# A change to a kernel

A Trainium2 kernel in raw Bass for eight cores. Each change is traced through the code before it is run; then its result is given, and at the end why.

## The reference

~~~python
import jax, jax.numpy as jnp
from jax import lax
import numpy as np
D_MODEL = 1024
BATCH = 16
SEQ = 2048
DEPTH = 2
N_MIXERS = 2
N_HGRN_LAYERS = (DEPTH + N_MIXERS - 1) // N_MIXERS
N_CONV_LAYERS = DEPTH // N_MIXERS
MEM_LEN = 256
HGRN_HEADS = 8
HGRN_DIM = D_MODEL // HGRN_HEADS
HGRN_CHUNK = 64
CONV_WIDTH = 31
XATTN_HEADS = 4
XATTN_DIM = D_MODEL // XATTN_HEADS
D_FF = 2816
RMS_EPS = 1e-6
LN_EPS = 1e-5
kernel_name = "hgrn2_conformer_conv_interleaved_macaron_memxattn"
def rms_norm(x, g):
    xf = x.astype(jnp.float32)
    y = xf * lax.rsqrt(jnp.mean(xf * xf, axis=-1, keepdims=True) + RMS_EPS)
    return (y * g.astype(jnp.float32)).astype(x.dtype)
def layer_norm(x, g, b):
    xf = x.astype(jnp.float32)
    mu = jnp.mean(xf, axis=-1, keepdims=True)
    var = jnp.mean(jnp.square(xf - mu), axis=-1, keepdims=True)
    y = (xf - mu) * lax.rsqrt(var + LN_EPS)
    return (y * g.astype(jnp.float32) + b.astype(jnp.float32)).astype(x.dtype)
def swiglu_ffn(h, w_in, w_out):
    gate, up = jnp.split(h @ w_in, 2, axis=-1)
    return (jax.nn.silu(gate) * up) @ w_out
def hgrn2_mixer(h, w_in, head_norm, w_out, lb):
    B, S, D = h.shape
    n_chunks = S // HGRN_CHUNK
    f32 = jnp.float32
    q, f, i, g = jnp.split(h @ w_in, 4, axis=-1)
    q = jax.nn.silu(q.astype(f32))
    ff = f.astype(f32)
    lbf = lb.astype(f32)
    log_forget = jnp.log(lbf + (1.0 - lbf) * jax.nn.sigmoid(ff))
    k = (1.0 - lbf) * jax.nn.sigmoid(-ff)
    v = i.astype(f32)
    def to_chunks(t):
        return t.reshape(B, n_chunks, HGRN_CHUNK, HGRN_HEADS, HGRN_DIM).transpose(1, 0, 3, 2, 4)
    causal = jnp.tril(jnp.ones((HGRN_CHUNK, HGRN_CHUNK), dtype=bool))
    def chunk_step(state, inp):
        qb, kb, vb, gb = inp
        G = jnp.cumsum(gb, axis=2)
        o_inter = jnp.einsum('bhtk,bhkv->bhtv', qb * jnp.exp(G), state)
        diff = G[:, :, :, None, :] - G[:, :, None, :, :]
        decay = jnp.exp(jnp.where(causal[None, None, :, :, None], diff, -jnp.inf))
        scores = jnp.einsum('bhtk,bhsk,bhtsk->bhts', qb, kb, decay)
        o_intra = jnp.einsum('bhts,bhsv->bhtv', scores, vb)
        G_last = G[:, :, -1:, :]
        k_dec = kb * jnp.exp(G_last - G)
        new_state = state * jnp.exp(G_last[:, :, 0, :, None]) + jnp.einsum('bhsk,bhsv->bhkv', k_dec, vb)
        return new_state, o_inter + o_intra
    state0 = jnp.zeros((B, HGRN_HEADS, HGRN_DIM, HGRN_DIM), f32)
    _, o = lax.scan(chunk_step, state0, (to_chunks(q), to_chunks(k), to_chunks(v), to_chunks(log_forget)))
    o = o.transpose(1, 0, 3, 2, 4).reshape(B, S, HGRN_HEADS, HGRN_DIM).astype(h.dtype)
    o = rms_norm(o, head_norm.reshape(HGRN_HEADS, HGRN_DIM)).reshape(B, S, D)
    o = o * jax.nn.silu(g)
    return o @ w_out
def conformer_conv_mixer(h, w_in, b_in, dw, dw_b, ln_g, ln_b, w_out, b_out):
    D = h.shape[-1]
    a, gate = jnp.split(h @ w_in + b_in, 2, axis=-1)
    u = a * jax.nn.sigmoid(gate)
    u = lax.conv_general_dilated(
        u, dw.astype(u.dtype)[:, None, :], window_strides=(1,),
        padding=[(CONV_WIDTH - 1, 0)],
        dimension_numbers=('NWC', 'WIO', 'NWC'), feature_group_count=D) + dw_b
    u = jax.nn.silu(layer_norm(u, ln_g, ln_b))
    return u @ w_out + b_out
def memory_cross_attention(h, mem_n, wq, wkv, wo):
    B, S, D = h.shape
    q = (h @ wq).reshape(B, S, XATTN_HEADS, XATTN_DIM)
    k, v = jnp.split(mem_n @ wkv, 2, axis=-1)
    k = k.reshape(B, MEM_LEN, XATTN_HEADS, XATTN_DIM)
    v = v.reshape(B, MEM_LEN, XATTN_HEADS, XATTN_DIM)
    s = jnp.einsum('bshd,bmhd->bhsm', q, k).astype(jnp.float32) * (XATTN_DIM ** -0.5)
    p = jax.nn.softmax(s, axis=-1).astype(v.dtype)
    o = jnp.einsum('bhsm,bmhd->bshd', p, v).reshape(B, S, D)
    return o @ wo
def setup_inputs(seed: int = 0) -> dict:
    key = jax.random.key(seed)
    ks = iter(jax.random.split(key, 40))
    D, F, L = D_MODEL, D_FF, DEPTH
    nA, nB = N_HGRN_LAYERS, N_CONV_LAYERS
    def w(shape, fan_in):
        return jax.random.normal(next(ks), shape, jnp.float32) * (fan_in ** -0.5)
    def gain(shape):
        return 1.0 + 0.02 * jax.random.normal(next(ks), shape, jnp.float32)
    def bias(shape):
        return 0.02 * jax.random.normal(next(ks), shape, jnp.float32)
    return {
        "x": jax.random.normal(next(ks), (BATCH, SEQ, D), jnp.float32),
        "mem": jax.random.normal(next(ks), (BATCH, MEM_LEN, D), jnp.float32),
        "ffn1_norm": gain((L, D)),
        "ffn1_w_in": w((L, D, 2 * F), D),
        "ffn1_w_out": w((L, F, D), F),
        "mix_norm": gain((L, D)),
        "hgrn_w_in": w((nA, D, 4 * D), D),
        "hgrn_head_norm": gain((nA, D)),
        "hgrn_w_out": w((nA, D, D), D),
        "hgrn_lb_logits": 0.1 * jax.random.normal(next(ks), (nA + 1, D), jnp.float32),
        "conv_w_in": w((nB, D, 2 * D), D),
        "conv_b_in": bias((nB, 2 * D)),
        "conv_dw": w((nB, CONV_WIDTH, D), CONV_WIDTH),
        "conv_dw_b": bias((nB, D)),
        "conv_ln_g": gain((nB, D)),
        "conv_ln_b": bias((nB, D)),
        "conv_w_out": w((nB, D, D), D),
        "conv_b_out": bias((nB, D)),
        "xattn_norm": gain((L, D)),
        "xattn_wq": w((L, D, D), D),
        "xattn_wkv": w((L, D, 2 * D), D),
        "xattn_wo": w((L, D, D), D),
        "ffn2_norm": gain((L, D)),
        "ffn2_w_in": w((L, D, 2 * F), D),
        "ffn2_w_out": w((L, F, D), F),
        "mem_norm": gain((D,)),
        "final_norm": gain((D,)),
    }
def reference(x, mem, ffn1_norm, ffn1_w_in, ffn1_w_out, mix_norm,
              hgrn_w_in, hgrn_head_norm, hgrn_w_out, hgrn_lb_logits,
              conv_w_in, conv_b_in, conv_dw, conv_dw_b, conv_ln_g, conv_ln_b, conv_w_out, conv_b_out,
              xattn_norm, xattn_wq, xattn_wkv, xattn_wo,
              ffn2_norm, ffn2_w_in, ffn2_w_out, mem_norm, final_norm):
    mem_n = rms_norm(mem, mem_norm)
    lower_bounds = jnp.cumsum(jax.nn.softmax(hgrn_lb_logits.astype(jnp.float32), axis=0), axis=0)
    h = x
    for layer in range(DEPTH):
        h = h + 0.5 * swiglu_ffn(rms_norm(h, ffn1_norm[layer]), ffn1_w_in[layer], ffn1_w_out[layer])
        hn = rms_norm(h, mix_norm[layer])
        j = layer // N_MIXERS
        if layer % N_MIXERS == 0:
            mixed = hgrn2_mixer(hn, hgrn_w_in[j], hgrn_head_norm[j], hgrn_w_out[j], lower_bounds[j])
        else:
            mixed = conformer_conv_mixer(hn, conv_w_in[j], conv_b_in[j], conv_dw[j], conv_dw_b[j],
                                         conv_ln_g[j], conv_ln_b[j], conv_w_out[j], conv_b_out[j])
        h = h + mixed.astype(h.dtype)
        h = h + memory_cross_attention(rms_norm(h, xattn_norm[layer]), mem_n,
                                       xattn_wq[layer], xattn_wkv[layer], xattn_wo[layer])
        h = h + 0.5 * swiglu_ffn(rms_norm(h, ffn2_norm[layer]), ffn2_w_in[layer], ffn2_w_out[layer])
    return rms_norm(h, final_norm)
~~~

## The kernel

This version passes the check below. Parts that the changes do not touch are left out, as marked.

~~~python
import numpy as np
import concourse.bass as bass
import concourse.mybir as mybir
from concourse.bass_utils import run_bass_kernel_spmd
F32 = mybir.dt.float32
BF16 = mybir.dt.bfloat16
AF = mybir.ActivationFunctionType
ALU = mybir.AluOpType
D = 1024
KC = 8
FF = 2816
FC = 22
# ... lines 13 to 16 left out
RMS_EPS = 1e-6
# ... lines 18 to 38 left out
    def matmul(self, out, lhsT, rhs, start, stop):
        k = 4.0 if rhs.dtype == F32 else 1.0
        self._set(max(60.0, k * cols(rhs) * 0.4167 + 4), 230.0)
    def transpose(self, out, in_, identity):
        k = 4.0 if in_.dtype == F32 else 1.0
        self._set(max(60.0, k * in_.shape[0] * 0.4167 + 8), 230.0)
    def activation(self, out, in_, func, bias=0.0, scale=1.0, accum_out=None):
        p = sum(0.0 if type(a) in (int, float) else 93.0 for a in (bias, scale))
        q = 0.0 if accum_out is None else 190.0
        self._set(90 + p + q + 0.833 * cols(in_), 180.0, TABLES.get(func, 0))
    def _dve(self, n, rate, fixed=160.0):
        self._set(fixed + n * rate, 90.0)
    def tensor_tensor(self, out, in0, in1, op):
        self._dve(cols(out), 0.52 if narrow(out, in0, in1) else 1.04)
    def scalar_tensor_tensor(self, out, in0, scalar, in1, op0, op1):
        self._dve(cols(out), 1.04, 120.0 if cols(out) <= 128 else 160.0)
    def tensor_scalar(self, out, in0, scalar1, scalar2, op0, op1=None):
        two = 0.5 if onchip(out, in0) else 1.0
        self._dve(cols(out), 1.04 * two * (0.5 if narrow(out, in0) else 1.0))
    def tensor_copy(self, out, in_):
        two = 0.5 if onchip(out, in_) else 1.0
        self._dve(cols(out), 1.04 * two * (0.5 if narrow(out, in_) else 1.0))
    def reciprocal(self, out, in_):
        self._dve(cols(out), 6.25)
    def tensor_tensor_scan(self, out, data0, data1, initial, op0, op1):
        self._dve(cols(out), 2.12)
    def tensor_reduce(self, out, in_, op, axis):
        self._dve(cols(in_), 1.04)
    def memset(self, ap, value):
        self._dve(cols(ap), 0.52)
    def affine_select(self, out, in_, pattern, compare_op, fill, base, channel_multiplier):
        self._dve(cols(out), 1.04)
    def dma_start(self, out, in_, allow_slow_non_contiguous=False):
        n = out.shape[0] * cols(out)
        self._set(60.0, 2000.0 + n * 4 / 230.0)
# ... lines 74 to 106 left out
class Prog:
# ... lines 108 to 125 left out
    def op(self, eng, fn, reads=(), writes=(), dma=False):
        idx = len(self.ops)
        deps = set()
        for k in reads:
            w = self.last_w.get(k)
            if w is not None:
                deps.add(w)
        for k in writes:
            w = self.last_w.get(k)
            if w is not None:
                deps.add(w)
            deps.update(self.readers.get(k, ()))
        for k in reads:
            self.readers.setdefault(k, []).append(idx)
        for k in writes:
            self.last_w[k] = idx
            self.readers[k] = []
        deps.discard(idx)
        m = self.meter
        fn(m)
        busy, late = m.busy, m.late
        if dma and eng == "pool":
            busy = 900.0
        elif eng == "pool":
            busy *= 2.0
        self.ops.append(dict(eng=eng, fn=fn, deps=deps, dma=dma, signal=False, busy=busy, late=late, table=m.table))
        return idx
# ... lines 153 to 156 left out
        after = [[] for _ in range(n)]
# ... lines 158 to 160 left out
        at = [0.0] * n
# ... lines 162 to 217 left out
    def emit(self, sems, dma_sems):
# ... lines 219 to 228 left out
        half = len(dma_sems) // 2
        slot_rr = {"sp": 0, "pool": 0}
        for e in ENGS:
            for o in per_eng[e]:
                if o["dma"]:
# ... lines 234 to 237 left out
                    o["sem"] = ("dma", s)
# ... lines 239 to 243 left out
        def semobj(s):
            return dma_sems[s[1]] if s[0] == "dma" else sems[s[1]]
# ... lines 246 to 277 left out
class ABuf:
# ... lines 279 to 289 left out
    def keys(self, lo=0, hi=None):
        hi = self.n if hi is None else hi
        b0 = self.off + lo * self.esz
        b1 = self.off + hi * self.esz
        return [("pg", i) for i in range(b0 // PG, (b1 - 1) // PG + 1)]
# ... lines 295 to 302 left out
    def take(self, n, dtype):
        esz = 4 if dtype == F32 else 2
        nb = (n * esz + PG - 1) // PG * PG
        assert self.off + nb <= self.nbytes, ("arena overflow", self.off, nb, self.nbytes)
        b = ABuf(self.arena, self.off, n, dtype)
        self.off += nb
        return b
def build(T=2048, NSEQ=2, stages=None, dump=None):
    NT = T // 128
    NB = T // 512
    ALL = ["ffn1_0", "mix_0", "xattn_0", "ffn2_0", "ffn1_1", "mix_1", "xattn_1", "ffn2_1", "final"]
    stages = ALL if stages is None else stages
    nc = bass.Bass("TRN2", target_bir_lowering=False)
    def din(name, shape):
        return nc.dram_tensor(name, list(shape), F32, kind="ExternalInput").ap()
# ... lines 318 to 325 left out
    hg_wout_d = din("hgrn_w_out", [1, D, D])
# ... lines 327 to 335 left out
    xa_norm_d = din("xattn_norm", [2, D])
    xa_wq_d = din("xattn_wq", [2, D, D])
    xa_wkv_d = din("xattn_wkv", [2, D, 2 * D])
    xa_wo_d = din("xattn_wo", [2, D, D])
    mem_norm_d = din("mem_norm", [D])
    fin_norm_d = din("final_norm", [D])
# ... lines 342 to 348 stand in the diff
        def sb(name, shape, dt):
            return es.enter_context(nc.sbuf_tensor(name, list(shape), dt))
        h = sb("h", [128, NT, D], F32)
# ... lines 352 to 358 stand in the diff
        onesf = sb("onesf", [128, 128], F32)
        maskT = sb("maskT", [128, 128], BF16)
        rmask = sb("rmask", [128, 512], F32)
        stat = sb("stat", [128, 3, 32], F32)
# ... lines 363 to 371 stand in the diff
        block = es.enter_context(nc.Block())
        P = Prog()
        CV = Carver(arena, ARENA_B)
        CV.base = HNT_B
        hnT_buf = ABuf(arena, 0, KC * T, BF16)
        hnT = hnT_buf.ap.rearrange("p (c t) -> p c t", t=T)
        memt_buf = ABuf(arena, ARENA_B - 8192, 2 * D, F32)
# ... lines 379 to 385 stand in the diff
            return ps[:, b, :]
        def psb16(b):
            return ps[:, b, :].bitcast(BF16)
        for blk in range(NB):
            P.op("sp", lambda e, blk=blk: e.dma_start(out=h[:, blk * 4:(blk + 1) * 4, :], in_=x_d[0, blk * 512:(blk + 1) * 512, :].rearrange("(t p) d -> p t d", p=128)),
                 writes=[("h", blk * 4 + i) for i in range(4)], dma=True)
        P.op("pool", lambda e: e.memset(identf[:], 0.0), writes=["identf"])
        P.op("pool", lambda e: e.affine_select(out=identf[:], in_=identf[:], pattern=[[-1, 128]], compare_op=ALU.not_equal, fill=1.0, base=0, channel_multiplier=1), reads=["identf"], writes=["identf"])
        P.op("pool", lambda e: e.tensor_copy(out=ident[:], in_=identf[:]), reads=["identf"], writes=["ident"])
        P.op("pool", lambda e: e.memset(onesf[:], 1.0), writes=["onesf"])
        P.op("pool", lambda e: e.tensor_copy(out=ones[:], in_=onesf[:]), reads=["onesf"], writes=["ones"])
        P.op("pool", lambda e: e.affine_select(out=onesf[:], in_=onesf[:], pattern=[[1, 128]], compare_op=ALU.is_ge, fill=0.0, base=0, channel_multiplier=-1), reads=["onesf"], writes=["onesf"])
# ... lines 398 to 405 stand in the diff
        load_vec(V_L1, hg_lb_d[1])
        load_vec(V_HN, hg_hn_d[0])
        load_vec(V_BA, cv_bin_d[0, 0:D])
        load_vec(V_BG, cv_bin_d[0, D:2 * D])
        load_vec(V_DWB, cv_dwb_d[0])
        load_vec(V_LNG, cv_lng_d[0])
        load_vec(V_LNB, cv_lnb_d[0])
# ... lines 413 to 419 stand in the diff
            P.op("pe", lambda e, c=c: e.transpose(out=ps[:, b0, c * 32:c * 32 + CW], in_=dwtok[:, c * 128:(c + 1) * 128], identity=identf[0:CW, 0:CW]), reads=dwtok_buf.keys() + ["identf"], writes=psk(b0))
        P.op("dve", lambda e: e.tensor_copy(out=dwT[:], in_=ps[:, b0, 0:256].rearrange("p (c j) -> p c j", j=32)[:, :, 0:CW]), reads=psk(b0), writes=["dwT"])
        def load_gain(slot, src):
# ... lines 423 to 430 stand in the diff
        def begin_norm(gain_src):
            g = gslot[0] % 2
            gslot[0] += 1
            load_gain(g, gain_src)
            return g
        def block_rstd(blk):
# ... lines 437 to 439 left out
            P.op("act", lambda e: e.activation(out=stat[:, 1, c0:c0 + 4], in_=stat[:, 0, c0:c0 + 4], func=AF.Sqrt, bias=RMS_EPS, scale=1.0 / D), reads=[("ss", c) for c in range(c0, c0 + 4)], writes=[("sd", blk)])
            P.op("dve", lambda e: e.reciprocal(out=stat[:, 2, c0:c0 + 4], in_=stat[:, 1, c0:c0 + 4]), reads=[("sd", blk)], writes=[("rstd", blk)])
        def norm_block(blk, g, skip_rstd=False):
            if not skip_rstd:
                block_rstd(blk)
            for tt in range(blk * 4, blk * 4 + 4):
                s = tt % 2
                P.op("dve", lambda e, tt=tt, s=s: e.scalar_tensor_tensor(out=hn_tok[:, s, :], in0=h[:, tt, :], scalar=stat[:, 2, tt:tt + 1], in1=gB[:, g, :], op0=ALU.mult, op1=ALU.mult),
                     reads=[("h", tt), ("rstd", blk), ("gB", g)], writes=[("hn_tok", s)])
                b = P.bank()
                for c in range(KC):
                    P.op("pe", lambda e, c=c, s=s, b=b: e.transpose(out=psb16(b)[:, c * 128:(c + 1) * 128], in_=hn_tok[:, s, c * 128:(c + 1) * 128], identity=ident[:]),
                         reads=[("hn_tok", s), "ident"], writes=psk(b))
                eng = "act" if tt % 2 == 0 else "dve"
                if eng == "act":
                    fn = lambda e, tt=tt, b=b: e.activation(out=hnT[:, :, tt * 128:(tt + 1) * 128], in_=psb16(b).rearrange("p (c t) -> p c t", t=128), func=AF.Copy)
                else:
                    fn = lambda e, tt=tt, b=b: e.tensor_copy(out=hnT[:, :, tt * 128:(tt + 1) * 128], in_=psb16(b).rearrange("p (c t) -> p c t", t=128))
                P.op(eng, fn, reads=psk(b), writes=[k for c in range(KC) for k in hnT_buf.keys(c * T + tt * 128, c * T + (tt + 1) * 128)])
        fin_stage = [ABuf(arena, ARENA_B - 16384 + i * 4096, D, F32) for i in range(2)]
        fin_i = [0]
        def final_block(blk, g, sq_i):
            block_rstd(blk)
            for tt in range(blk * 4, blk * 4 + 4):
                fs = fin_stage[fin_i[0] % 2]
                fin_i[0] += 1
                P.op("dve", lambda e, tt=tt, fs=fs: e.scalar_tensor_tensor(out=fs.ap, in0=h[:, tt, :], scalar=stat[:, 2, tt:tt + 1], in1=gB[:, g, :], op0=ALU.mult, op1=ALU.mult),
                     reads=[("h", tt), ("rstd", blk), ("gB", g)], writes=fs.keys())
                P.op("sp", lambda e, tt=tt, fs=fs: e.dma_start(out=y_d[sq_i, tt * 128:(tt + 1) * 128, :], in_=fs.ap), reads=fs.keys(), writes=[("y", sq_i, tt)], dma=True)
# ... lines 469 to 473 left out
        def wload(dst_ap, src_ap, wkeys):
            P.op("pool", lambda e: e.dma_start(out=dst_ap, in_=src_ap), writes=wkeys, dma=True)
        def add_to_h(tt, half, b):
            P.op("dve", lambda e: e.tensor_tensor(out=h[:, tt, half * 512:(half + 1) * 512], in0=psb(b), in1=h[:, tt, half * 512:(half + 1) * 512], op=ALU.add),
                 reads=psk(b) + [("h", tt)], writes=[("h", tt)])
        def emit_ffn(which, layer, hook):
# ... lines 480 to 482 left out
            NS = 3
            wi = [CV.take(KC * 512, BF16) for _ in range(NS)]
            wo = [CV.take(2 * D, BF16) for _ in range(NS)]
# ... lines 486 to 513 left out
            def outproj(g, blk, a):
# ... lines 515 to 517 left out
                for t4 in range(4):
                    tt = blk * 4 + t4
                    for half in range(2):
                        bo = P.bank()
# ... lines 522 to 540 left out
        def emit_xattn(layer, hook):
# ... lines 542 to 546 left out
            wo = CV.take(KC * D, BF16)
# ... lines 548 to 647 left out
        def emit_conv(hook):
# ... lines 649 to 727 left out
            def normalize_chunk(c):
                n = c % 2
                P.op("dve", lambda e: e.tensor_tensor(out=nrm[n].ap, in0=u2v[:, c, :], in1=meanB.ap, op=ALU.subtract), reads=u2.keys(c * 512, (c + 1) * 512) + meanB.keys(), writes=nrm[n].keys())
                P.op("dve", lambda e: e.tensor_tensor(out=nrm[n].ap, in0=nrm[n].ap, in1=rstdB.ap, op=ALU.mult), reads=nrm[n].keys() + rstdB.keys(), writes=nrm[n].keys())
                P.op("dve", lambda e: e.tensor_scalar(out=nrm[n].ap, in0=nrm[n].ap, scalar1=vecs[:, V_LNG, c:c + 1], scalar2=vecs[:, V_LNB, c:c + 1], op0=ALU.mult, op1=ALU.add),
                     reads=nrm[n].keys() + [("vec", V_LNG), ("vec", V_LNB)], writes=nrm[n].keys())
                P.op("act", lambda e: e.activation(out=yTv[:, c, :], in_=nrm[n].ap, func=AF.Silu), reads=nrm[n].keys(), writes=yT.keys(c * 512, (c + 1) * 512))
            for blk in range(NB):
                bs = P.bank(pin=True)
                bq = P.bank(pin=True)
                pend_stats = [None]
                for c in range(KC):
                    d, dgv = next_dg[0]
                    if not (blk == NB - 1 and c == KC - 1):
# ... lines 742 to 748 left out
                    if pend_out[0] is not None:
                        normalize_chunk(c)
                    P.op("dve", lambda e, b=b, c=c: e.tensor_scalar(out=u2v[:, c, :], in0=psb(b), scalar1=vecs[:, V_DWB, c:c + 1], scalar2=None, op0=ALU.add), reads=psk(b) + [("vec", V_DWB)], writes=u2.keys(c * 512, (c + 1) * 512))
                    P.op("act", lambda e, c=c, d=d: e.activation(out=u2b[d].ap, in_=u2v[:, c, :], func=AF.Copy), reads=u2.keys(c * 512, (c + 1) * 512), writes=u2b[d].keys())
                    P.op("act", lambda e, c=c, d=d: e.activation(out=sq[d].ap, in_=u2v[:, c, :], func=AF.Square), reads=u2.keys(c * 512, (c + 1) * 512), writes=sq[d].keys())
                    if pend_out[0] is not None and c == KC - 1:
                        conv_outproj(pend_out[0])
                        pend_out[0] = None
                    def stats_mm(bs=bs, bq=bq, c=c, d=d):
                        P.op("pe", lambda e: e.matmul(psb(bs), lhsT=ones[:], rhs=u2b[d].ap, start=(c == 0), stop=(c == KC - 1)), reads=u2b[d].keys() + ["ones"], writes=psk(bs))
                        P.op("pe", lambda e: e.matmul(psb(bq), lhsT=ones[:], rhs=sq[d].ap, start=(c == 0), stop=(c == KC - 1)), reads=sq[d].keys() + ["ones"], writes=psk(bq))
                    if pend_stats[0] is not None:
# ... lines 761 to 763 left out
                P.op("act", lambda e, bs=bs: e.activation(out=meanB.ap, in_=psb(bs), func=AF.Copy, scale=1.0 / D), reads=psk(bs), writes=meanB.keys())
                P.op("dve", lambda e: e.tensor_tensor(out=tmpB.ap, in0=meanB.ap, in1=meanB.ap, op=ALU.mult), reads=meanB.keys(), writes=tmpB.keys())
                P.op("dve", lambda e, bq=bq: e.scalar_tensor_tensor(out=tmpB.ap, in0=psb(bq), scalar=1.0 / D, in1=tmpB.ap, op0=ALU.mult, op1=ALU.subtract), reads=psk(bq) + tmpB.keys(), writes=tmpB.keys())
                P.unpin(bs)
                P.unpin(bq)
                P.op("act", lambda e: e.activation(out=tmpB.ap, in_=tmpB.ap, func=AF.Sqrt, bias=LN_EPS), reads=tmpB.keys(), writes=tmpB.keys())
                P.op("dve", lambda e: e.reciprocal(out=rstdB.ap, in_=tmpB.ap), reads=tmpB.keys(), writes=rstdB.keys())
                pend_out[0] = blk
            if hasattr(hook, "pre"):
                for blk in range(NB - 1):
                    hook.pre(blk)
            for c in range(KC):
                normalize_chunk(c)
            conv_outproj(pend_out[0])
            if hasattr(hook, "pre"):
                hook.pre(NB - 1)
            for blk in range(NB):
# ... lines 781 to 961 stand in the diff
                gslot[0] += 1
                load_gain(g, mem_norm_d)
                P.op("sp", lambda e, sq_i=sq_i: e.dma_start(out=memt[:], in_=mem_d[sq_i].rearrange("(t p) d -> p t d", p=128)), writes=memt_buf.keys(), dma=True)
                for mt in range(2):
                    norm_stats(memt[:, mt, :], 16 + mt, memt_buf.keys())
                P.op("act", lambda e: e.activation(out=stat[:, 1, 16:18], in_=stat[:, 0, 16:18], func=AF.Sqrt, bias=RMS_EPS, scale=1.0 / D), reads=[("ss", 16), ("ss", 17)], writes=[("sd", "m")])
                P.op("dve", lambda e: e.reciprocal(out=stat[:, 2, 16:18], in_=stat[:, 1, 16:18]), reads=[("sd", "m")], writes=[("rstd", "m")])
                for mt in range(2):
                    s = mt % 2
                    P.op("dve", lambda e, mt=mt, s=s, g=g: e.scalar_tensor_tensor(out=hn_tok[:, s, :], in0=memt[:, mt, :], scalar=stat[:, 2, 16 + mt:17 + mt], in1=gB[:, g, :], op0=ALU.mult, op1=ALU.mult),
                         reads=memt_buf.keys() + [("rstd", "m"), ("gB", g)], writes=[("hn_tok", s)])
                    b = P.bank()
                    for c in range(KC):
                        P.op("pe", lambda e, c=c, s=s, b=b: e.transpose(out=psb16(b)[:, c * 128:(c + 1) * 128], in_=hn_tok[:, s, c * 128:(c + 1) * 128], identity=ident[:]),
                             reads=[("hn_tok", s), "ident"], writes=psk(b))
                    P.op("dve", lambda e, mt=mt, b=b: e.tensor_copy(out=memnT[:, :, mt * 128:(mt + 1) * 128], in_=psb16(b).rearrange("p (c t) -> p c t", t=128)), reads=psk(b), writes=["memnT"])
# ... lines 978 to 988 left out
            def store_block(blk, sq_i=sq_i):
                for tt in range(blk * 4, blk * 4 + 4):
                    P.op("sp", lambda e, tt=tt: e.dma_start(out=y_d[sq_i, tt * 128:(tt + 1) * 128, :], in_=h[:, tt, :]), reads=[("h", tt)], writes=[("y", sq_i, tt)], dma=True)
            def load_x_block(sq, blk):
                P.op("sp", lambda e: e.dma_start(out=h[:, blk * 4:(blk + 1) * 4, :], in_=x_d[sq, blk * 512:(blk + 1) * 512, :].rearrange("(t p) d -> p t d", p=128)),
                     writes=[("h", blk * 4 + i) for i in range(4)], dma=True)
# ... lines 995 to 1005 left out
            if not seq_stages:
                hk = tail_hook_factory()
                for blk in range(NB):
                    hk(blk)
            else:
                g0 = begin_norm(seq_stages[0][0])
                for blk in range(NB):
                    norm_block(blk, g0)
                for i, (gsrc, emit_fn) in enumerate(seq_stages):
# ... lines 1015 to 1047 left out
def kernel(**inputs):
    arrs = {k: np.ascontiguousarray(np.asarray(inputs[k], dtype=np.float32)) for k in _IN_NAMES}
    B, T, _ = arrs["x"].shape
# ... lines 1051 to 1060 left out
~~~

## The check

Each version is built for the chip and then run in the instruction-level simulator with its race detector on. The run must end, and the outputs must be finite and agree with the reference within bounds. A version can fail by a data race, a semaphore race, a deadlock, NaN or inf, wrong values, a read of memory that it has not written, or a refusal by the build. The simulator fills memory that was never written with NaN and refuses most reads of bytes that still belong to an earlier tile.

## Change 1, to the kernel above

~~~diff
--- before.py
+++ after.py
@@ -342,7 +342,7 @@
     y_d = nc.dram_tensor("y", [NSEQ, T, D], F32, kind="ExternalOutput").ap()
     dbg_d = nc.dram_tensor("dbg", [128, 8, 512], F32, kind="ExternalOutput").ap() if dump is not None else None
     HNT_B = KC * T * 2
-    ARENA_B = HNT_B + 84 * 1024
+    ARENA_B = HNT_B + 87 * 1024
     from contextlib import ExitStack
     es = ExitStack()
     with es:
@@ -352,7 +352,7 @@
         arena = sb("arena", [128, ARENA_B // 4], F32)
         gB = sb("gB", [128, 2, D], F32)
         hn_tok = sb("hn_tok", [128, 2, D], BF16)
-        junk = sb("junk", [128, 2, D], BF16)
+        junk = sb("junk", [128, D], BF16)
         ident = sb("ident", [128, 128], BF16)
         identf = sb("identf", [128, 128], F32)
         ones = sb("ones", [128, 128], BF16)
@@ -363,9 +363,7 @@
         vecs = sb("vecs", [128, 16, 8], F32)
         dwT = sb("dwT", [128, KC, CW], F32)
         memnT = sb("memnT", [128, KC, MEM], BF16)
-        stf = sb("stf", [128, 128], F32)
-        stb = sb("stb", [128, 128], BF16)
-        sttmp = sb("sttmp", [128, 128], F32)
+        eg = sb("eg", [128, 3, 4], F32)
         ps = es.enter_context(nc.psum_tensor("ps", [128, 8, 512], F32))
         sems = {e: es.enter_context(nc.semaphore("s_" + e)) for e in ENGS}
         dma_sems = [es.enter_context(nc.semaphore("dq%d" % i)) for i in range(24)]
@@ -379,7 +377,7 @@
         memt = memt_buf.ap.rearrange("p (t d) -> p t d", d=D)
         dwtok_buf = ABuf(arena, ARENA_B - 8192 - 4096, D, F32)
         dwtok = dwtok_buf.ap[0:CW, :]
-        V_LB, V_OML, V_NOML, V_HN, V_BA, V_BG, V_DWB, V_LNG, V_LNB, V_L0, V_L1 = range(11)
+        V_LB, V_OML, V_NOML, V_HN, V_BA, V_BG, V_DWB, V_LNG, V_LNB, V_L0, V_L1, V_BT, V_NH, V_LC = range(14)
         def psk(b):
             return [("ps", b)]
         def psb(b):
@@ -398,8 +396,6 @@
         P.op("pool", lambda e: e.tensor_copy(out=maskT[:], in_=onesf[:]), reads=["onesf"], writes=["maskT"])
         P.op("pool", lambda e: e.memset(rmask[:], 1.0), writes=["rmask"])
         P.op("pool", lambda e: e.memset(rmask[:].rearrange("p (c t) -> p c t", t=128)[:, :, 0:1], 0.0), reads=["rmask"], writes=["rmask"])
-        P.op("pool", lambda e: e.memset(stf[:], 0.0), writes=["stf"])
-        P.op("pool", lambda e: e.memset(stb[:], 0.0), writes=["stb"])
         def load_vec(slot, src):
             P.op("sp", lambda e: e.dma_start(out=vecs[:, slot, :], in_=src.rearrange("(c p) -> p c", p=128), allow_slow_non_contiguous=True), writes=[("vec", slot)], dma=True)
         load_vec(V_L0, hg_lb_d[0])
@@ -413,7 +409,9 @@
         P.op("dve", lambda e: e.tensor_tensor(out=vecs[:, V_LB, :], in0=vecs[:, V_L0, :], in1=vecs[:, V_L1, :], op=ALU.subtract), reads=[("vec", V_L0), ("vec", V_L1)], writes=[("vec", V_LB)])
         P.op("act", lambda e: e.activation(out=vecs[:, V_LB, :], in_=vecs[:, V_LB, :], func=AF.Sigmoid), reads=[("vec", V_LB)], writes=[("vec", V_LB)])
         P.op("dve", lambda e: e.tensor_scalar(out=vecs[:, V_OML, :], in0=vecs[:, V_LB, :], scalar1=-1.0, scalar2=1.0, op0=ALU.mult, op1=ALU.add), reads=[("vec", V_LB)], writes=[("vec", V_OML)])
-        P.op("dve", lambda e: e.tensor_scalar(out=vecs[:, V_NOML, :], in0=vecs[:, V_LB, :], scalar1=1.0, scalar2=-1.0, op0=ALU.mult, op1=ALU.add), reads=[("vec", V_LB)], writes=[("vec", V_NOML)])
+        P.op("dve", lambda e: e.tensor_scalar(out=vecs[:, V_NH, :], in0=vecs[:, V_OML, :], scalar1=-0.5, scalar2=None, op0=ALU.mult), reads=[("vec", V_OML)], writes=[("vec", V_NH)])
+        P.op("dve", lambda e: e.tensor_tensor(out=vecs[:, V_BT, :], in0=vecs[:, V_LB, :], in1=vecs[:, V_NH, :], op=ALU.subtract), reads=[("vec", V_LB), ("vec", V_NH)], writes=[("vec", V_BT)])
+        P.op("act", lambda e: e.activation(out=vecs[:, V_LC, :], in_=vecs[:, V_OML, :], func=AF.Ln, scale=0.5), reads=[("vec", V_OML)], writes=[("vec", V_LC)])
         P.op("sp", lambda e: e.dma_start(out=dwtok[:], in_=cv_dw_d[0]), writes=dwtok_buf.keys(), dma=True)
         b0 = P.bank()
         for c in range(KC):
@@ -423,8 +421,7 @@
             P.op("sp", lambda e: e.dma_start(out=gB[:, slot, :], in_=src.partition_broadcast(128)), writes=[("gB", slot)], dma=True)
         gslot = [0]
         def norm_stats(src_tile_ap, col, rkeys):
-            js = col % 2
-            P.op("act", lambda e: e.activation(out=junk[:, js, :], in_=src_tile_ap, func=AF.Square, accum_out=stat[:, 0, col:col + 1]), reads=rkeys, writes=[("ss", col), ("junk", js)])
+            P.op("act", lambda e: e.activation(out=junk[:], in_=src_tile_ap, func=AF.Square, accum_out=stat[:, 0, col:col + 1]), reads=rkeys, writes=[("ss", col), "junk"])
         def norm_rstd(n):
             P.op("act", lambda e: e.activation(out=stat[:, 1, 0:n], in_=stat[:, 0, 0:n], func=AF.Sqrt, bias=RMS_EPS, scale=1.0 / D), reads=[("ss", c) for c in range(n)], writes=["sd"])
             P.op("dve", lambda e: e.reciprocal(out=stat[:, 2, 0:n], in_=stat[:, 1, 0:n]), reads=["sd"], writes=["rstd"])
@@ -781,181 +778,165 @@
                 hook(blk)
         def emit_hgrn(hook):
             CV.reset()
+            GH = 4
+            NWO = 5
             wi = [CV.take(KC * 512, BF16) for _ in range(2)]
-            wo = [CV.take(D, BF16) for _ in range(3)]
-            NSL = 2
-            SQ = [CV.take(512, F32) for _ in range(NSL)]
-            SG = [CV.take(512, F32) for _ in range(NSL)]
-            A = [CV.take(512, F32) for _ in range(NSL)]
-            Bf = [CV.take(512, F32) for _ in range(NSL)]
-            Cf = [CV.take(512, F32) for _ in range(NSL)]
-            qs = [CV.take(512, BF16) for _ in range(NSL)]
-            gs = [CV.take(512, BF16) for _ in range(NSL)]
-            qg = [CV.take(512, BF16) for _ in range(NSL)]
-            kg = [CV.take(512, BF16) for _ in range(NSL)]
-            vt = [CV.take(512, BF16) for _ in range(NSL)]
-            scT = [CV.take(512, BF16) for _ in range(NSL)]
-            kgt = [CV.take(512, BF16) for _ in range(NSL)]
-            dSe = [CV.take(512, F32) for _ in range(NSL)]
-            stF = [CV.take(512, F32) for _ in range(NSL)]
-            stB = [CV.take(512, BF16) for _ in range(NSL)]
+            wo = [CV.take(D, BF16) for _ in range(NWO)]
+            ogT = [[CV.take(512, BF16) for _ in range(NB)] for _ in range(GH)]
+            SQ = [CV.take(512, F32) for _ in range(2)]
+            A = [CV.take(512, F32) for _ in range(2)]
+            Bf = [CV.take(512, F32) for _ in range(2)]
+            Cf = [CV.take(512, F32) for _ in range(2)]
+            gs = [CV.take(512, BF16) for _ in range(3)]
+            qg = [CV.take(512, BF16) for _ in range(3)]
+            vt = [CV.take(512, BF16) for _ in range(3)]
+            kg = [CV.take(512, BF16) for _ in range(2)]
+            kgt = [CV.take(512, BF16) for _ in range(2)]
+            scT = [CV.take(512, BF16) for _ in range(2)]
+            U = [CV.take(512, F32) for _ in range(2)]
+            Sb = [CV.take(512, BF16) for _ in range(2)]
             sqo = [CV.take(512, BF16) for _ in range(2)]
-            rsB = [CV.take(512, F32) for _ in range(2)]
-            og = [CV.take(512, F32) for _ in range(2)]
-            ogT = [CV.take(512, BF16) for _ in range(2)]
+            rs = [CV.take(512, F32) for _ in range(2)]
             def load_head(hd):
                 s = hd % 2
                 v = wi[s].ap.rearrange("p (a k n) -> p a k n", a=4, n=128)
-                for a in range(4):
+                for a in (1, 0, 3, 2):
                     wload(v[:, a], hg_win_d[0][:, a * D + hd * 128:a * D + (hd + 1) * 128].rearrange("(k p) n -> p k n", p=128), wi[s].keys(a * KC * 128, (a + 1) * KC * 128))
-                wload(wo[hd % 3].ap, hg_wout_d[0][hd * 128:(hd + 1) * 128, :], wo[hd % 3].keys())
-            def proj(hd, blk, u):
+            def load_out(hd):
+                wload(wo[hd % NWO].ap, hg_wout_d[0][hd * 128:(hd + 1) * 128, :], wo[hd % NWO].keys())
+            def quad(buf):
+                return buf.ap.rearrange("p (t n) -> p t n", n=128)
+            def proj(i):
+                hd, blk = units[i]
                 s = hd % 2
+                t, u = i % 2, i % 3
                 v = wi[s].ap.rearrange("p (a k n) -> p a k n", a=4, n=128)
-                lbc = vecs[:, V_LB, hd:hd + 1]
-                omlc = vecs[:, V_OML, hd:hd + 1]
-                nomlc = vecs[:, V_NOML, hd:hd + 1]
                 def grp(a):
                     bb = P.bank()
                     for k in range(KC):
-                        P.op("pe", lambda e, bb=bb, a=a, k=k: e.matmul(psb(bb), lhsT=v[:, a, k, :], rhs=hnT[:, k, blk * 512:(blk + 1) * 512], start=(k == 0), stop=(k == KC - 1)),
+                        P.op("pe", lambda e, k=k: e.matmul(psb(bb), lhsT=v[:, a, k, :], rhs=hnT[:, k, blk * 512:(blk + 1) * 512], start=(k == 0), stop=(k == KC - 1)),
                              reads=wi[s].keys(a * KC * 128, (a + 1) * KC * 128) + hnT_keys(blk), writes=psk(bb))
                     return bb
                 bf = grp(1)
+                P.op("act", lambda e: e.activation(out=A[t].ap, in_=psb(bf), func=AF.Tanh, scale=-0.5), reads=psk(bf), writes=A[t].keys())
+                yield
                 bq = grp(0)
+                P.op("act", lambda e: e.activation(out=SQ[t].ap, in_=psb(bq), func=AF.Silu), reads=psk(bq), writes=SQ[t].keys())
                 bgt = grp(3)
-                P.op("act", lambda e: e.activation(out=A[u].ap, in_=psb(bf), func=AF.Sigmoid), reads=psk(bf), writes=A[u].keys())
-                P.op("act", lambda e: e.activation(out=SQ[u].ap, in_=psb(bq), func=AF.Sigmoid), reads=psk(bq), writes=SQ[u].keys())
-                P.op("act", lambda e: e.activation(out=SG[u].ap, in_=psb(bgt), func=AF.Sigmoid), reads=psk(bgt), writes=SG[u].keys())
-                P.op("act", lambda e: e.activation(out=Bf[u].ap, in_=A[u].ap, func=AF.Ln, scale=omlc, bias=lbc), reads=A[u].keys() + [("vec", V_LB), ("vec", V_OML)], writes=Bf[u].keys())
-                P.op("dve", lambda e: e.tensor_tensor(out=SQ[u].ap, in0=psb(bq), in1=SQ[u].ap, op=ALU.mult), reads=psk(bq) + SQ[u].keys(), writes=SQ[u].keys())
-                P.op("dve", lambda e: e.tensor_tensor(out=gs[u].ap, in0=psb(bgt), in1=SG[u].ap, op=ALU.mult), reads=psk(bgt) + SG[u].keys(), writes=gs[u].keys())
-                P.op("pool", lambda e: e.tensor_scalar(out=A[u].ap, in0=A[u].ap, scalar1=nomlc, scalar2=omlc, op0=ALU.mult, op1=ALU.add), reads=A[u].keys() + [("vec", V_NOML), ("vec", V_OML)], writes=A[u].keys())
-                P.op("dve", lambda e: e.tensor_tensor_scan(out=Cf[u].ap, data0=rmask[:], data1=Bf[u].ap, initial=0.0, op0=ALU.mult, op1=ALU.add), reads=Bf[u].keys() + ["rmask"], writes=Cf[u].keys())
-                P.op("act", lambda e: e.activation(out=Bf[u].ap, in_=Cf[u].ap, func=AF.Exp), reads=Cf[u].keys(), writes=Bf[u].keys())
-                P.op("act", lambda e: e.activation(out=Cf[u].ap, in_=Cf[u].ap, func=AF.Exp, scale=-1.0), reads=Cf[u].keys(), writes=Cf[u].keys())
-                P.op("pool", lambda e: e.tensor_tensor(out=qg[u].ap, in0=SQ[u].ap, in1=Bf[u].ap, op=ALU.mult), reads=SQ[u].keys() + Bf[u].keys(), writes=qg[u].keys())
-                P.op("pool", lambda e: e.tensor_tensor(out=kg[u].ap, in0=A[u].ap, in1=Cf[u].ap, op=ALU.mult), reads=A[u].keys() + Cf[u].keys(), writes=kg[u].keys())
+                P.op("act", lambda e: e.activation(out=gs[u].ap, in_=psb(bgt), func=AF.Silu), reads=psk(bgt), writes=gs[u].keys())
+                P.op("act", lambda e: e.activation(out=Bf[t].ap, in_=A[t].ap, func=AF.Ln, scale=vecs[:, V_NH, hd:hd + 1], bias=vecs[:, V_BT, hd:hd + 1]), reads=A[t].keys() + [("vec", V_NH), ("vec", V_BT)], writes=Bf[t].keys())
+                P.op("dve", lambda e: e.tensor_tensor_scan(out=Cf[t].ap, data0=rmask[:], data1=Bf[t].ap, initial=0.0, op0=ALU.mult, op1=ALU.add), reads=Bf[t].keys() + ["rmask"], writes=Cf[t].keys())
+                P.op("act", lambda e: e.activation(out=Bf[t].ap, in_=Cf[t].ap, func=AF.Exp), reads=Cf[t].keys(), writes=Bf[t].keys())
+                P.op("act", lambda e: e.activation(out=Cf[t].ap, in_=Cf[t].ap, func=AF.Exp, scale=-1.0, bias=vecs[:, V_LC, hd:hd + 1]), reads=Cf[t].keys() + [("vec", V_LC)], writes=Cf[t].keys())
+                P.op("dve", lambda e: e.scalar_tensor_tensor(out=kg[t].ap, in0=A[t].ap, scalar=1.0, in1=Cf[t].ap, op0=ALU.add, op1=ALU.mult), reads=A[t].keys() + Cf[t].keys(), writes=kg[t].keys())
+                P.op("pool", lambda e: e.tensor_tensor(out=qg[u].ap, in0=SQ[t].ap, in1=Bf[t].ap, op=ALU.mult), reads=SQ[t].keys() + Bf[t].keys(), writes=qg[u].keys())
+                P.op("pool", lambda e: e.tensor_copy(out=eg[:, u, :], in_=quad(Bf[t])[:, :, 127]), reads=Bf[t].keys(), writes=[("eg", u)])
                 yield
                 bv = P.bank()
                 for t4 in range(4):
                     for k in range(KC):
                         P.op("pe", lambda e, t4=t4, k=k: e.matmul(ps[:, bv, t4 * 128:(t4 + 1) * 128], lhsT=hnT[:, k, blk * 512 + t4 * 128:blk * 512 + (t4 + 1) * 128], rhs=v[:, 2, k, :], start=(k == 0), stop=(k == KC - 1)),
                              reads=wi[s].keys(2 * KC * 128, 3 * KC * 128) + hnT_keys(blk), writes=psk(bv))
-                P.op("dve", lambda e: e.tensor_copy(out=vt[u].ap, in_=psb(bv)), reads=psk(bv), writes=vt[u].keys())
-                if dump is not None and hd == dump[0] and blk == dump[1]:
-                    for di_, bufd in enumerate((A[u], Bf[u], Cf[u], qg[u], kg[u], vt[u], gs[u])):
-                        P.op("pool", lambda e, di_=di_, bufd=bufd: e.dma_start(out=dbg_d[:, di_, :], in_=bufd.ap), reads=bufd.keys(), writes=[("dbg", di_)], dma=True)
+                P.op("act", lambda e: e.activation(out=vt[u].ap, in_=psb(bv), func=AF.Copy), reads=psk(bv), writes=vt[u].keys())
                 yield
-            ri = [0]
-            def rec(hd, blk, u):
-                s = hd % 2
-                vtv = vt[u].ap.rearrange("p (t n) -> p t n", n=128)
-                scTv = scT[u].ap.rearrange("p (t n) -> p t n", n=128)
-                dSev = dSe[u].ap.rearrange("p (t n) -> p t n", n=128)
-                stFv = stF[u].ap.rearrange("p (t n) -> p t n", n=128)
-                stBv = stB[u].ap.rearrange("p (t n) -> p t n", n=128)
-                if blk == 0:
-                    carry_f, carry_b, carry_k = stf[:], stb[:], ["stf", "stb"]
-                else:
-                    pf = stF[1 - u].ap.rearrange("p (t n) -> p t n", n=128)
-                    pb = stB[1 - u].ap.rearrange("p (t n) -> p t n", n=128)
-                    carry_f, carry_b, carry_k = pf[:, 3, :], pb[:, 3, :], stF[1 - u].keys() + stB[1 - u].keys()
+            def rec(i):
+                hd, blk = units[i]
+                t, u = i % 2, i % 3
+                pt, pu = (i - 1) % 2, (i - 1) % 3
+                vtv, scTv, kgtv, Uv, Sbv = quad(vt[u]), quad(scT[t]), quad(kgt[t]), quad(U[t]), quad(Sb[t])
                 bsc = P.bank()
                 for c in range(4):
                     cs = slice(c * 128, (c + 1) * 128)
-                    P.op("pe", lambda e, cs=cs: e.matmul(ps[:, bsc, cs], lhsT=kg[u].ap[:, cs], rhs=qg[u].ap[:, cs], start=True, stop=True), reads=kg[u].keys() + qg[u].keys(), writes=psk(bsc))
+                    P.op("pe", lambda e, cs=cs: e.matmul(ps[:, bsc, cs], lhsT=kg[t].ap[:, cs], rhs=qg[u].ap[:, cs], start=True, stop=True), reads=kg[t].keys() + qg[u].keys(), writes=psk(bsc))
                 bkt = P.bank()
                 for c in range(4):
                     cs = slice(c * 128, (c + 1) * 128)
-                    P.op("pe", lambda e, cs=cs: e.transpose(out=psb16(bkt)[:, cs], in_=kg[u].ap[:, cs], identity=ident[:]), reads=kg[u].keys() + ["ident"], writes=psk(bkt))
-                P.op("dve", lambda e: e.tensor_tensor(out=scTv, in0=ps[:, bsc, :].rearrange("p (t n) -> p t n", n=128), in1=maskT[:, None, :].to_broadcast([128, 4, 128]), op=ALU.mult), reads=psk(bsc) + ["maskT"], writes=scT[u].keys())
-                P.op("act", lambda e: e.activation(out=kgt[u].ap, in_=psb16(bkt)[:, 0:512], func=AF.Copy), reads=psk(bkt), writes=kgt[u].keys())
+                    P.op("pe", lambda e, cs=cs: e.transpose(out=psb16(bkt)[:, cs], in_=kg[t].ap[:, cs], identity=ident[:]), reads=kg[t].keys() + ["ident"], writes=psk(bkt))
+                P.op("dve", lambda e: e.tensor_copy(out=kgt[t].ap, in_=psb16(bkt)[:, 0:512]), reads=psk(bkt), writes=kgt[t].keys())
+                P.op("dve", lambda e: e.tensor_tensor(out=scTv, in0=ps[:, bsc, :].rearrange("p (t n) -> p t n", n=128), in1=maskT[:, None, :].to_broadcast([128, 4, 128]), op=ALU.mult), reads=psk(bsc) + ["maskT"], writes=scT[t].keys())
                 yield
                 bds = P.bank()
                 for c in range(4):
                     cs = slice(c * 128, (c + 1) * 128)
-                    P.op("pe", lambda e, c=c, cs=cs: e.matmul(ps[:, bds, cs], lhsT=kgt[u].ap[:, cs], rhs=vtv[:, c, :], start=True, stop=True), reads=kgt[u].keys() + vt[u].keys(), writes=psk(bds))
-                egls = [Bf[u].ap[:, c * 128 + 127:c * 128 + 128] for c in range(4)]
+                    P.op("pe", lambda e, c=c, cs=cs: e.matmul(ps[:, bds, cs], lhsT=kgtv[:, c, :], rhs=vtv[:, c, :], start=True, stop=True), reads=kgt[t].keys() + vt[u].keys(), writes=psk(bds))
                 for c in range(4):
                     cs = slice(c * 128, (c + 1) * 128)
-                    P.op("dve", lambda e, c=c, cs=cs: e.tensor_scalar(out=dSev[:, c, :], in0=ps[:, bds, cs], scalar1=egls[c], scalar2=None, op0=ALU.mult), reads=psk(bds) + Bf[u].keys(), writes=dSe[u].keys(c * 128, (c + 1) * 128))
-                for c in range(4):
-                    prev = carry_f if c == 0 else stFv[:, c - 1, :]
-                    pk = carry_k if c == 0 else stF[u].keys((c - 1) * 128, c * 128)
-                    P.op("dve", lambda e, c=c, prev=prev: e.scalar_tensor_tensor(out=stFv[:, c, :], in0=prev, scalar=egls[c], in1=dSev[:, c, :], op0=ALU.mult, op1=ALU.add),
-                         reads=pk + Bf[u].keys() + dSe[u].keys(c * 128, (c + 1) * 128), writes=stF[u].keys(c * 128, (c + 1) * 128))
-                    P.op("dve", lambda e, c=c, prev=prev: e.scalar_tensor_tensor(out=stBv[:, c, :], in0=prev, scalar=egls[c], in1=dSev[:, c, :], op0=ALU.mult, op1=ALU.add),
-                         reads=pk + Bf[u].keys() + dSe[u].keys(c * 128, (c + 1) * 128), writes=stB[u].keys(c * 128, (c + 1) * 128))
+                    if c == 0 and blk == 0:
+                        P.op("dve", lambda e, cs=cs: e.tensor_copy(out=Uv[:, 0, :], in_=ps[:, bds, cs]), reads=psk(bds), writes=U[t].keys(0, 128))
+                        continue
+                    if c == 0:
+                        prev, prevk, sc, sck = quad(U[pt])[:, 3, :], U[pt].keys(384, 512), eg[:, pu, 3:4], ("eg", pu)
+                    else:
+                        prev, prevk, sc, sck = Uv[:, c - 1, :], U[t].keys((c - 1) * 128, c * 128), eg[:, u, c - 1:c], ("eg", u)
+                    P.op("dve", lambda e, c=c, cs=cs, prev=prev, sc=sc: e.scalar_tensor_tensor(out=Uv[:, c, :], in0=prev, scalar=sc, in1=ps[:, bds, cs], op0=ALU.mult, op1=ALU.add),
+                         reads=prevk + [sck] + psk(bds), writes=U[t].keys(c * 128, (c + 1) * 128))
+                P.op("pool", lambda e: e.tensor_tensor(out=Sbv, in0=Uv, in1=eg[:, u, :, None].to_broadcast([128, 4, 128]), op=ALU.mult), reads=U[t].keys() + [("eg", u)], writes=Sb[t].keys())
                 yield
                 bo = P.bank()
                 for c in range(4):
                     cs = slice(c * 128, (c + 1) * 128)
-                    P.op("pe", lambda e, c=c, cs=cs: e.matmul(ps[:, bo, cs], lhsT=vtv[:, c, :], rhs=scTv[:, c, :], start=True, stop=False), reads=vt[u].keys() + scT[u].keys(), writes=psk(bo))
-                    sb_prev = carry_b if c == 0 else stBv[:, c - 1, :]
-                    sk = carry_k if c == 0 else stB[u].keys((c - 1) * 128, c * 128)
-                    P.op("pe", lambda e, cs=cs, sb_prev=sb_prev: e.matmul(ps[:, bo, cs], lhsT=sb_prev, rhs=qg[u].ap[:, cs], start=False, stop=True), reads=sk + qg[u].keys(), writes=psk(bo))
-                o = ri[0] % 2
-                ri[0] += 1
-                P.op("act", lambda e: e.activation(out=sqo[o].ap, in_=psb(bo), func=AF.Square), reads=psk(bo), writes=sqo[o].keys())
+                    first = c == 0 and blk == 0
+                    P.op("pe", lambda e, c=c, cs=cs, first=first: e.matmul(ps[:, bo, cs], lhsT=vtv[:, c, :], rhs=scTv[:, c, :], start=True, stop=first), reads=vt[u].keys() + scT[t].keys(), writes=psk(bo))
+                    if first:
+                        continue
+                    pb, pbk = (quad(Sb[pt])[:, 3, :], Sb[pt].keys(384, 512)) if c == 0 else (Sbv[:, c - 1, :], Sb[t].keys((c - 1) * 128, c * 128))
+                    P.op("pe", lambda e, cs=cs, pb=pb: e.matmul(ps[:, bo, cs], lhsT=pb, rhs=qg[u].ap[:, cs], start=False, stop=True), reads=pbk + qg[u].keys(), writes=psk(bo))
+                P.op("act", lambda e: e.activation(out=sqo[t].ap, in_=psb(bo), func=AF.Square), reads=psk(bo), writes=sqo[t].keys())
+                yield
                 bs = P.bank()
-                P.op("pe", lambda e: e.matmul(psb(bs), lhsT=ones[:], rhs=sqo[o].ap, start=True, stop=True), reads=sqo[o].keys() + ["ones"], writes=psk(bs))
-                P.op("act", lambda e: e.activation(out=rsB[o].ap, in_=psb(bs), func=AF.Ln, bias=RMS_EPS, scale=1.0 / 128), reads=psk(bs), writes=rsB[o].keys())
-                P.op("act", lambda e: e.activation(out=rsB[o].ap, in_=rsB[o].ap, func=AF.Exp, scale=-0.5), reads=rsB[o].keys(), writes=rsB[o].keys())
-                P.op("dve", lambda e: e.tensor_tensor(out=og[o].ap, in0=psb(bo), in1=rsB[o].ap, op=ALU.mult), reads=psk(bo) + rsB[o].keys(), writes=og[o].keys())
-                P.op("dve", lambda e: e.scalar_tensor_tensor(out=ogT[o].ap, in0=og[o].ap, scalar=vecs[:, V_HN, hd:hd + 1], in1=gs[u].ap, op0=ALU.mult, op1=ALU.mult), reads=og[o].keys() + gs[u].keys() + [("vec", V_HN)], writes=ogT[o].keys())
-                rec_o[(hd, blk)] = o
+                P.op("pe", lambda e: e.matmul(psb(bs), lhsT=ones[:], rhs=sqo[t].ap, start=True, stop=True), reads=sqo[t].keys() + ["ones"], writes=psk(bs))
+                P.op("act", lambda e: e.activation(out=rs[t].ap, in_=psb(bs), func=AF.Ln, bias=RMS_EPS, scale=1.0 / 128), reads=psk(bs), writes=rs[t].keys())
+                P.op("act", lambda e: e.activation(out=rs[t].ap, in_=rs[t].ap, func=AF.Exp, scale=-0.5), reads=rs[t].keys(), writes=rs[t].keys())
+                P.op("pool", lambda e: e.tensor_tensor(out=rs[t].ap, in0=rs[t].ap, in1=gs[u].ap, op=ALU.mult), reads=rs[t].keys() + gs[u].keys(), writes=rs[t].keys())
+                dst = ogT[hd % GH][blk]
+                P.op("dve", lambda e: e.scalar_tensor_tensor(out=dst.ap, in0=psb(bo), scalar=vecs[:, V_HN, hd:hd + 1], in1=rs[t].ap, op0=ALU.mult, op1=ALU.mult), reads=psk(bo) + rs[t].keys() + [("vec", V_HN)], writes=dst.keys())
                 yield
-            rec_o = {}
-            def outp(hd, blk):
-                o = rec_o[(hd, blk)]
-                w = wo[hd % 3]
+            def outp(i):
+                hd, blk = units[i]
+                if hd % GH != GH - 1:
+                    return
                 for t4 in range(4):
                     tt = blk * 4 + t4
                     for half in range(2):
                         b = P.bank()
-                        P.op("pe", lambda e, b=b, t4=t4, half=half: e.matmul(psb(b), lhsT=ogT[o].ap[:, t4 * 128:(t4 + 1) * 128], rhs=w.ap[:, half * 512:(half + 1) * 512], start=True, stop=True),
-                             reads=ogT[o].keys() + w.keys(), writes=psk(b))
+                        for j in range(GH):
+                            w, src = wo[(hd - GH + 1 + j) % NWO], ogT[j][blk]
+                            P.op("pe", lambda e, b=b, t4=t4, half=half, j=j, w=w, src=src: e.matmul(psb(b), lhsT=src.ap[:, t4 * 128:(t4 + 1) * 128], rhs=w.ap[:, half * 512:(half + 1) * 512], start=(j == 0), stop=(j == GH - 1)),
+                                 reads=src.keys() + w.keys(), writes=psk(b))
                         add_to_h(tt, half, b)
-                    yield
+                    if t4 % 2:
+                        yield
                 if hd == KC - 1:
                     hook(blk)
-            def interleave(gens):
-                alive = [g for g in gens if g is not None]
-                while alive:
-                    for gen in list(alive):
-                        try:
-                            next(gen)
-                        except StopIteration:
-                            alive.remove(gen)
             units = [(hd, blk) for hd in range(KC) for blk in range(NB)]
+            n = len(units)
             load_head(0)
             def step(gen):
                 if gen is not None:
-                    try:
-                        next(gen)
-                    except StopIteration:
-                        pass
+                    next(gen, None)
             def drain(gen):
                 if gen is not None:
                     for _ in gen:
                         pass
-            n = len(units)
             for i in range(n + 2):
-                gp = proj(units[i][0], units[i][1], i % NSL) if i < n else None
-                gr = rec(units[i - 1][0], units[i - 1][1], (i - 1) % NSL) if 1 <= i <= n else None
-                go = outp(*units[i - 2]) if 2 <= i <= n + 1 else None
+                gp = proj(i) if i < n else None
+                gr = rec(i - 1) if 1 <= i <= n else None
+                go = outp(i - 2) if 2 <= i else None
+                step(gp)
+                step(gr)
+                step(go)
+                step(gp)
                 step(gr)
                 step(gr)
-                step(gp)
-                step(go)
                 step(go)
                 step(gp)
+                drain(gr)
                 drain(go)
-                drain(gr)
                 drain(gp)
                 if i < n and units[i][1] == 0 and units[i][0] + 1 < KC:
                     load_head(units[i][0] + 1)
+                if i < n and units[i][1] == NB - 1:
+                    load_out(units[i][0])
         for sq_i in range(NSEQ):
             if any(st.startswith("xattn") for st in stages):
                 g = gslot[0] % 2
~~~

### Trace

1. Hunks in order.
 - `ARENA_B` grows from 84 to 87 KiB above `HNT_B`.
 - `junk` drops to one slot.
 - `stf`, `stb` and `sttmp` go; `eg` [128,3,4] F32 arrives.
 - `V_BT, V_NH, V_LC` become vec slots 11 to 13.
 - The two state memsets go; `V_NOML` is no longer written and three new vectors are.
 - `norm_stats` uses the key "junk".
 - `emit_hgrn` is rewritten: `NWO = 5` output-weight slots, `ogT` as 4 heads by NB blocks, `gs/qg/vt` in three slots, recurrence on `U`/`Sb`, a four-head out-projection into one bank, a new step order, and `load_out` separated from `load_head`.

2. SBUF total at T=2048 (NT=16, NB=4). Arena 32768+89088=121856; h 65536 gives 187392; gB 8192 gives 195584; hn_tok 4096 gives 199680; junk 2048 gives 201728. ident, identf, ones, onesf and maskT add 1792, giving 203520. rmask 2048, stat 384, vecs 512, dwT 992, memnT 4096 and eg 48 give 211600. The Trainium skill (SBUF) puts about 208 KiB, 212992 bytes, as usable. The change is +3072-2048-1280+48 = -208 bytes, so the tensors fit.

3. Arena in `emit_hgrn`: wi 16384, wo 10240, ogT 16384, SQ/A/Bf/Cf 16384, gs/qg/vt 9216, kg/kgt/scT 6144, U 4096, Sb 2048, sqo 2048, rs 4096. The sum is 87040, against 89088 above the base. It fits with 2048 left, provided that PG does not round a 1024-byte buffer up. The old list had twenty such buffers and summed to 79872 out of 86016, so PG=2048 would have overflowed it. The tail overlaps `memt_buf`, but both sides use page keys.

4. New vectors. `V_NH` reads `V_OML`; `V_BT` reads `V_LB` and `V_NH`; `V_LC` reads `V_OML`. Each is written and keyed before the heads. With A=tanh(-f/2), `Ln(NH*A + BT)` is ln(lb + oml/2 - oml*A/2), the log forget. `(A+1)*exp(-G + ln(oml/2))` is k*exp(-G). Both agree with the reference. Slot 13 lies inside the 16 of `vecs`. The new `proj` does not read `V_NOML`.

5. Recurrence. `U_c = eg_{c-1}*U_{c-1} + dS_c` and `Sb_c = U_c*eg_c`, so Sb is the true state. At block 0, chunk 0, `tensor_copy` starts U and the state matmul is skipped with `stop=first`, which replaces the zero `stf/stb`. At block 1, chunk 0, `eg[:, pu, 3:4]` and `quad(U[pt])[:, 3, :]` belong to the previous unit. Is eg[pu] overwritten too soon? In iteration 6, rec(5) reads eg slots 1 and 2 (units 4 and 5), while proj(6) writes slot 0. It is not.

6. Other rotations. kg[t] is written by proj(i) and read by rec(i) in iteration i+1, where proj(i+1) writes the other slot. qg, gs and vt have three slots. Sb[pt] is read in the third phase of rec while the same unit writes Sb[t]. These hold. ogT[0][0] for head 0 is read by outp(12) in iteration 14 and rewritten for head 4 by rec(16) in iteration 17. It holds.

7. PSUM. Can `bo`, now read across a yield, be handed out again? After `step(gr)` allocates bo, `step(go)` takes at most four banks, `step(gp)` takes bv, and `drain(gr)` takes bs before the last read of bo. That is six allocations, seven banks in all. The body of `bank()` is left out; under plain rotation over eight banks bo survives. The hook runs in `drain(go)`, after `drain(gr)`. In bo each 128-column pair closes before the next `start=True`, so the clearing of bank bits that the Trainium skill (PSUM) describes harms no open sum.

8. Operands. The Pool ops touch SQ, Bf, qg, eg, U, Sb, rs and gs, all in SBUF; no Pool operand is in PSUM. Each DVE op reading `ps` has only one tensor input there: `in1=ps[:, bds, cs]` beside Uv, or `in0=psb(bo)` beside rs. These close. For `junk`, the changed write names one whole-buffer key.

9. Input weights. `load_head(hd+1)` is called after unit (hd, 0), so its writes to wi[(hd+1)%2] follow the last reads by head hd-1. Head 1 is traced as loaded at the end of iteration 0 and first used in iteration 4. This closes.

10. Output weights. Is `wo[hd % NWO]` written before `outp` reads it? `outp` returns unless `hd % GH == GH - 1`. The first working call is for unit 12, (3,0), and `go = outp(i - 2)` places it at i=14. It reads `wo[(hd - GH + 1 + j) % NWO]`, slots 0, 1, 2 and 3. The loader is `if i < n and units[i][1] == NB - 1: load_out(units[i][0])`, at the end of the body. Heads 0, 1 and 2 load after iterations 3, 7 and 11. Head 3 loads after iteration 15.

11. Thus outp(12) in iteration 14 and outp(13) in iteration 15 are traced before wo[3] is filled for head 3. outp(14) and outp(15), in iterations 16 and 17, come after it. Could the scheduler put the load first? `op` builds dependencies in trace order: the matmul takes `last_w` of the older writer, and the later DMA writes keys in whose `readers` the matmul stands. The load must wait for the wrong read. Ordering is therefore enforced, and no race arises from this fault.

12. The second group repeats it. Head 7 has units 28 to 31, and outp(28) and outp(29) run in iterations 30 and 31. Their slots are 4, 0, 1 and 2. Slot 2 for head 7 is loaded only at the end of iteration 31, so blocks 0 and 1 use slot 2 with head 2's weights, loaded after iteration 11. Those are finite, initialized weights for the wrong head, on every schedule. With NB=2 the load would come in time (after 2hd+1, before 2hd+2), but SEQ=2048 gives NB=4.

13. What does slot 3 hold in the first group? It lies at 22528 to 24576 above the carve base. The FFN stage before it takes `wi` first among the printed carves, three slots of 8192 bytes, so wi[2] spans 16384 to 24576. The reset and the FFN loads are in left-out lines; with the usual reset these bytes are FFN weights, finite bf16. The arena is one raw tensor, so no tile ownership guards these bytes. A never-written reading would need that range untouched by ffn1_0, which the printed carve makes unlikely.

14. Size of the error. `ogT` is normalised to unit scale per head and gated, and `hgrn_w_out` has deviation 1/32. For blocks 0 and 1, two of eight head contributions use unrelated weights of like size. That puts an error of some tenths on a residual of order one, over 1024 of 2048 tokens per sequence. Later layers carry it and attenuation by bf16-level bounds is not plausible.

15. Weighing. Space, slot rotation, algebra and bank lifetime close, the last with `bank()` unseen. The certain fault is `load_out` being traced after the first two `outp` blocks of each head group. The reads are ordered, and land on stale data. The forecast is finite wrong outputs, with a read of unwritten bytes as the lesser possibility.

Verdict before the run: it gives wrong values (chance of passing: 3 in 100).

### Result

The version gave wrong values.

~~~text
output 0 (16, 2048, 1024): relative error 2.732e-01 (under 2e-2 is asked for); farthest at (4, 792, 227): 2.6666715145111084 for 0.22482436895370483
~~~

## Trying a fix

Steps 10 to 12 found this fault. The worst element, (4, 792, 227), is at token 792, in block 1 of a block pair they name; 2.732e-01 against 2e-2 fits step 14's size. The repair must trace `load_out` for heads 3 and 7 before iterations 14 and 30.

~~~diff
--- before.py
+++ after.py
@@ -936,5 +936,5 @@
                 if i < n and units[i][1] == 0 and units[i][0] + 1 < KC:
                     load_head(units[i][0] + 1)
-                if i < n and units[i][1] == NB - 1:
+                if i < n and units[i][1] == 0:
                     load_out(units[i][0])
         for sq_i in range(NSEQ):
~~~

The loads of heads 3 and 7 now follow iterations 12 and 28, ahead of their first readers at 14 and 30. Five slots still suffice: head 5 reuses slot 0 after iteration 20, past the last read of head 0 at 17; heads 6 and 7 come later still. Space and banks are unchanged. The remaining risk is a second fault in the left-out scheduler, `bank()` or the new arithmetic, hidden by the large error; the traced algebra makes it small. Chance of passing: 93 in 100.

The patched version passed the check.

The pass confirms that, once the loads of heads 3 and 7 are traced before their first readers, no second fault fails the check; the patched version was not run on a chip. The patch cures the fault and gives up no part of the change. With four blocks, testing `== 1` would also serve, since the loads would end iterations 13 and 29. Folding `load_out` into `load_head` with five slots would not: head 5 would overwrite slot 0 after iteration 16, before `outp(15)` reads it in iteration 17.

## Why change 1 failed

The deciding rule comes from the code: `op` takes `last_w` in trace order and makes a later DMA wait for the earlier readers, so a load traced after its consumer cannot reach it. Before the change, `load_head` also loaded the output weights, one head ahead, which protected these reads. A chip would be harmed, since the built program itself orders the wrong read first (not run).

The trace in hindsight. The forecast before the run was right. Steps 10 to 12 decided it by laying the iteration of each load beside that of its first reader, for both head groups, and they hold. The recount gives 211600 bytes of SBUF, 87040 bytes of carves, seven banks from bo to bs, and the slots 4, 0, 1 and 2 for head 7. Step 13 rested on left-out lines for the contents of slot 3, and step 7 on the unseen body of `bank()`; step 14's size was an estimate. The first result shows a finite error, which settles step 13's doubt. The patched version leaves arena and banks alone and passes, which bears out steps 3 and 7.

To carry over. When a weight load is separated from its consumer and the consumer is regrouped, lay the iteration of each load beside the iteration of the first read for every block, because a builder that takes dependencies in trace order will faithfully enforce a read of the old contents.
